# A change to a kernel

A Trainium2 kernel in Tile. Each change is traced through the code before it is run; then its result is given, and at the end why.

## The inputs

From the reference program:

~~~python
D_MODEL = 2048
BATCH = 1
SEQ = 256
DEPTH = 1
HEAD_DIM = 128
N_HEADS_TOTAL = D_MODEL // HEAD_DIM
N_HEADS_A = N_HEADS_TOTAL // 2
N_HEADS_B = N_HEADS_TOTAL - N_HEADS_A
DIFF_QK_DIM = HEAD_DIM // 2
WIDTH_A = N_HEADS_A * HEAD_DIM
WIDTH_B = N_HEADS_B * HEAD_DIM
MIX_WIDTH = WIDTH_A + WIDTH_B
IN_PROJ_WIDTH = 3 * WIDTH_A + 3 * WIDTH_B
DILATED_PATTERNS = ((128, 1), (512, 4), (2048, 16))
D_FF = -(-8 * D_MODEL // (3 * 256)) * 256
ROPE_THETA = 10000.0
RMS_EPS = 1e-6
Q_BLOCK = 128
CHUNK = 64
ROPE_THETA_2 = 500000.0
N_MEM = 256
EPS = 1e-6
MLA_HEADS = 8
MLA_NOPE = 128
MLA_ROPE = 64
MLA_V = 128
MLA_Q_LORA = 512
MLA_KV_LORA = 256
DSA_HEADS = 8
DSA_HEAD_DIM = 128
DSA_ROT = DSA_HEAD_DIM // 4
IDX_HEADS = 16
IDX_DIM = 64
IDX_ROT = IDX_DIM // 4
TOPK_MAX = 256
X_HEADS = 4
X_HEAD_DIM = 128
D_FF_2 = 4 * D_MODEL
MIX_WIDTH_2 = MLA_HEADS * MLA_V + DSA_HEADS * DSA_HEAD_DIM
D_IN = int(sum(IN_SPLITS))
_drawn_inputs = setup_inputs
def setup_inputs(seed=0):
    out = dict(first_inputs(seed))
    for name, value in second_inputs(seed + 1).items():
        if name != "x":
            out[name + "_2"] = value
    return out
def setup_inputs(seed=0):
    import zlib
    import numpy as np
    out = dict(_drawn_inputs(seed))
    spreads = {}
    factors = {'g_out_a': 2.715,
     'lambda_q1': 2.81,
     'lambda_k1': 8.0,
     'lambda_q2': 8.0,
     'g_subln_b': 3.432,
     'g_mix_2': 2.994,
     'g_cq_2': 8.0,
     'g_ckv_2': 8.0,
     'g_cross_2': 8.0,
     'g_mem_2': 8.0,
     'g_mlp_2': 9.739,
     'g_final_2': 7.868}
    for name, (base, spread) in spreads.items():
        noise = np.random.default_rng([zlib.crc32(name.encode()), seed]).standard_normal(out[name].shape)
        drawn = base * np.exp(spread * noise) if base else spread * noise
        out[name] = __import__('jax').numpy.asarray(drawn.astype(out[name].dtype))
    for name, factor in factors.items():
        out[name] = (out[name] * factor).astype(out[name].dtype)
    return out
~~~

## The kernel

This version passes the check below. Parts that the changes do not touch are left out, as marked.

~~~python
import math
from collections import deque
from contextlib import ExitStack, nullcontext
import numpy as np
import concourse.bass as bass
import concourse.tile as tile
from concourse import mybir
from concourse._compat import with_exitstack
F32 = mybir.dt.float32
F32R = mybir.dt.float32r
I32 = mybir.dt.int32
AF = mybir.ActivationFunctionType
ALU = mybir.AluOpType
AX = mybir.AxisListType
PSUM = bass.MemoryType.PSUM
D = 2048
OFF4 = 100
EPS = 1e-6
NEG = -1e30
LOW = -3e38
ADD, SUB, MUL, MAX, MIN = ALU.add, ALU.subtract, ALU.mult, ALU.max, ALU.min
# ... lines 22 to 29 stand in the diff
            per = max(1, 1024 // w)
            self.pieces = [list(range(a, min(a + per, nk))) for a in range(0, nk, per)]
        else:
            self.pieces = [None]
class Stream:
    def __init__(self, tc, rawp, hip, lop, bufs, ahead):
        self.tc, self.nc, self.rawp, self.hip, self.lop = tc, tc.nc, rawp, hip, lop
        self.items, self.flat = [], []
        self.loaded = self.split = self.held = 0
        self.bufs, self.ahead = bufs, ahead
    def add(self, item):
        item.pos = len(self.items)
        self.items.append(item)
        self.flat += [(item, i) for i in range(len(item.pieces))]
        item.last = len(self.flat) - 1
        return item
    def load(self):
        while self.held < self.bufs and self.loaded < len(self.items):
            it = self.items[self.loaded]
            self.loaded += 1
            self.held += 1
            it.raw = self.rawp.tile([128, it.nk, it.w], F32, name="raw")
            for dst, src in it.loads:
                self.nc.sync.dma_start(dst(it.raw), src)
    def upto(self, n):
        nc = self.nc
        self.load()
        while self.split < min(n, len(self.flat)):
            item, i = self.flat[self.split]
            if item.pos >= self.loaded:
# ... lines 60 to 66 stand in the diff
                continue
            ks = item.pieces[i]
            a, b = ks[0], ks[-1] + 1
            hi = self.hip.tile([128, b - a, item.w], F32R, name="hi")
            lo = self.lop.tile([128, b - a, item.w], F32R, name="lo")
            nc.scalar.copy(hi, item.raw[:, a:b])
            nc.vector.tensor_tensor(lo, item.raw[:, a:b], hi.bitcast(F32), op=SUB)
            for k in ks:
                item.parts.append((item.kts[k], hi[:, k - a], lo[:, k - a]))
            if i == len(item.pieces) - 1:
                self.held -= 1
                self.load()
    def use(self, item):
        self.upto(item.last + 1)
        assert len(item.parts) == item.nk
        self.upto(item.last + 1 + self.ahead)
        return item.parts
class Unit:
    def __init__(self, items, halves):
        self.items, self.halves = items, halves
@with_exitstack
def fused_blocks_kernel(ctx: ExitStack, tc: tile.TileContext, io, out):
    nc = tc.nc
    V, A, G, T = nc.vector, nc.scalar, nc.gpsimd, nc.tensor
    cst = ctx.enter_context(tc.tile_pool(name="cst", bufs=1))
    big = ctx.enter_context(tc.tile_pool(name="big", bufs=12))
    rawp = ctx.enter_context(tc.tile_pool(name="rawp", bufs=4))
    hip = ctx.enter_context(tc.tile_pool(name="hip", bufs=5))
    lop = ctx.enter_context(tc.tile_pool(name="lop", bufs=5))
    scr = ctx.enter_context(tc.tile_pool(name="scr", bufs=2))
    sml = ctx.enter_context(tc.tile_pool(name="sml", bufs=4))
    accp = ctx.enter_context(tc.tile_pool(name="accp", bufs=4, space=PSUM))
    mip = ctx.enter_context(tc.tile_pool(name="mip", bufs=4, space=PSUM))
    def b8(shape, name, dt=F32):
        return big.tile(shape, dt, name=name, tag="b8")
    def sc2(shape, name, dt=F32):
        return scr.tile(shape, dt, name=name, tag="s2", bufs=6)
    def sc1(shape, name):
        return scr.tile(shape, F32, name=name, tag="s1", bufs=7)
    def sm(n, name):
        return sml.tile([128, n], F32, name=name, tag="sm", bufs=24)
    def bank():
        return mip.tile([128, 512], F32, name="mi")
    S = Stream(tc, rawp, hip, lop, 4, 4)
    OFF1 = 200
    OFF2 = 200
    OFF3 = 200
    def wsrc(w, r0, nk, c0, n):
        return w[r0:r0 + 128 * nk, c0:c0 + n].rearrange("(k p) n -> p k n", p=128)
    def witem(w, kt0, nk, cols, kbase=0):
        wd = sum(n for _, n in cols)
        loads, o = [], 0
        for c0, n in cols:
# ... lines 120 to 122 left out
    def unit(w, k0, k1, cols, between=None):
        wd = sum(n for _, n in cols)
        step = min(2 if wd > 512 else 4, k1 - k0)
        items = []
        for kt in range(k0, k1, step):
            items.append(S.add(witem(w, kt, min(step, k1 - kt), cols)))
            if between:
                for it in between.pop(0) if between else []:
                    S.add(it)
        halves = [(a, min(512, wd - a)) for a in range(0, wd, 512)]
        return Unit(items, halves)
    def spread(extra, n):
        q, r = divmod(len(extra), n)
        res, i = [], 0
        for j in range(n):
            m = q + (1 if j < r else 0)
            res.append(extra[i:i + m])
# ... lines 140 to 170 stand in the diff
    for p in range(last + 1):
        n = -(-PANELS[p] // 2)
# ... lines 173 to 183 stand in the diff
        k0 = i * 8
        k1 = k0 + ffw[i][1] // 128
        return [unit(w, k0, k1, [(c * 1024, 1024)]) for c in range(2)]
    exf = spread(ada_gtf[1], 16)
    for i, (c0, n) in enumerate(ffw):
        u_gate.append(unit(io["w_gate"], 0, 16, [(c0, n)], exf[i * 4:i * 4 + 4]))
        if i:
            u_down.append(plan_down(io["w_down"], i - 1))
        u_up.append(unit(io["w_up"], 0, 16, [(c0, n)]))
    u_down.append(plan_down(io["w_down"], 5))
    w2 = io["w_in_2"]
    u2_c = unit(w2, 0, 16, [(0, 832), (4928, 80)])
    u2_qi = unit(w2, 0, 16, [(3904, 1024)])
    u2_q = unit(w2, 0, 16, [(832, 1024)])
    u2_k = unit(w2, 0, 16, [(1856, 1024)])
    u2_v = unit(w2, 0, 16, [(2880, 1024)])
    u2_qb = [unit(io["w_qb_2"], 0, 4, [(c, min(1024, 1536 - c))]) for c in (0, 1024)]
    u2_kvb = [unit(io["w_kvb_2"], 0, 2, [(c * 1024, 1024)]) for c in range(2)]
    u2_out = {h: [unit(io["w_out_2"], 8 * h, 8 * h + 8, [(c * 1024, 1024)]) for c in range(2)] for h in (1, 0)}
    u_mk = unit(io["w_k_cross_2"], 0, 16, [(0, 512)])
    u_xq = unit(io["w_q_cross_2"], 0, 16, [(0, 512)])
    u_mv = unit(io["w_v_cross_2"], 0, 16, [(0, 512)])
    u_xo = [unit(io["w_o_cross_2"], 0, 4, [(c * 1024, 1024)]) for c in range(2)]
    u_up2, u_down2 = [], []
    for i in range(8):
# ... lines 209 to 215 stand in the diff
            try:
                next(side[0])
                return
            except StopIteration:
                side.popleft()
    def drain(until=None):
# ... lines 222 to 227 stand in the diff
        for i, item in enumerate(u.items):
            parts = S.use(item)
            for c0, n in u.halves:
                for kt, wh, wl in parts:
                    first = kt == u.items[0].kts[0]
                    last = kt == u.items[-1].kts[-1]
                    for t in range(2):
                        if (c0, t) not in ps:
                            ps[c0, t] = accp.tile([128, 512], F32, name="acc")
                        p = ps[c0, t][:, :n]
                        T.matmul(p, xh(kt, t), wh[:, c0:c0 + n], start=first, stop=False)
                        T.matmul(p, xh(kt, t), wl[:, c0:c0 + n], start=False, stop=False)
                        T.matmul(p, xl(kt, t), wh[:, c0:c0 + n], start=False, stop=last)
                        debt[0] += rate
                        while debt[0] >= 1:
                            debt[0] -= 1
                            pump()
                if i == ni - 1:
                    for t in range(2):
                        evac(c0, n, t, ps[c0, t][:, :n])
            if pre and i in pre:
# ... lines 249 to 270 stand in the diff
    G.memset(mhalf, -0.5)
    def rstd_of(ss, n, width, name="rstd", pool=None):
        m = sm(n, name + "m")
        V.tensor_scalar(m, ss, 1.0 / width, EPS, op0=MUL, op1=ADD)
# ... lines 275 to 280 stand in the diff
    A.activation(sil, pt[:, :16], AF.Silu)
# ... lines 282 to 304 stand in the diff
        V.tensor_scalar(cb[:, 0:16], cb[:, 0:16], 1.0, None, op0=ADD)
        V.tensor_scalar(cb[:, 119:120], cb[:, 119:120], 1.0 - (0.8 - 0.6), None, op0=MUL)
        yield
        pf = sc2([4, 128], "pf")
        V.tensor_copy(pf, pi)
        ps = bank()
        T.transpose(ps[:, :4], pf, ident[:4, :4])
        pc = sm(4, "pc")
        V.tensor_copy(pc, ps[:, :4])
        ang = sc2([128, 192], "ang")
        for i in range(2):
            V.tensor_scalar(ang[:, i * 64:(i + 1) * 64], inv[:, :64], pc[:, i:i + 1], None, op0=MUL)
            V.tensor_scalar(ang[:, 128 + i * 32:160 + i * 32], inv[:, 64:], pc[:, 2 + i:3 + i], None, op0=MUL)
        yield
# ... lines 319 to 332 left out
        A.activation(kk, ang, AF.Sin, scale=0.5)
        V.tensor_tensor(kk, kk, kk, op=MUL)
# ... lines 335 to 339 left out
        V.tensor_reduce(ls, pr, axis=AX.X, op=ADD)
# ... lines 341 to 345 left out
    gmix, gcross, gmem, gmlp = (cb[:, 48 + 16 * i:64 + 16 * i] for i in range(4))
# ... lines 347 to 350 left out
        ps = bank()
# ... lines 352 to 354 left out
    P = [b8([128, 2, 1024], f"p{u}") for u in range(6)]
    def mod_parts(hi, lo, src, kts, gs, bs):
        for i in range(0, len(kts), 2):
            ps = bank()
            m = min(2, len(kts) - i)
            for j in range(m):
                kt = kts[i + j]
                for t in range(2):
                    T.transpose(ps[:, j * 256 + t * 128:j * 256 + (t + 1) * 128],
                                src[t][:, kt * 128:(kt + 1) * 128], ident)
            tm = sc2([128, 2, 256], "tm")
            for j in range(m):
                A.activation(tm[:, j], ps[:, j * 256:(j + 1) * 256], AF.Identity,
                             scale=gs(i + j), bias=bs(i + j))
            A.copy(hi[:, i:i + m], tm[:, :m])
            V.tensor_tensor(lo[:, i:i + m], tm[:, :m], hi[:, i:i + m].bitcast(F32), op=SUB)
    def gain_parts(hi, lo, ps, w, g):
        A.activation(hi, ps, AF.Copy, scale=g)
        V.scalar_tensor_tensor(lo, ps, g, hi.bitcast(F32), op0=MUL, op1=SUB)
    hpan = {}
    def panel(p):
        n, k = PANELS[p], kp[p]
        st = pan[p][0]
        ps = columns(st, 0, n)
        gs = sm(n, "gs")
        bs = sm(n, "bs")
        V.tensor_tensor(gs, ps[:, 0:n], bsc[:, k:k + n], op=ADD)
        V.tensor_tensor(gs, gs, gpa[:, k:k + n], op=MUL)
        ps = columns(st, 1, n)
        V.tensor_tensor(bs, ps[:, 0:n], bsh[:, k:k + n], op=ADD)
        if n <= 4:
            h = b8([128, 2, n, 256], "hpan", F32R)
            hi, lo = h[:, 0], h[:, 1]
        else:
            hi, lo = (b8([128, n, 256], "hpan", F32R) for _ in range(2))
# ... lines 390 to 395 stand in the diff
        off, step = tab
        cs = sincos[:, 0, off:off + w * step:step][:, None, :].to_broadcast([128, n, w])
        sn = sincos[:, 1, off:off + w * step:step][:, None, :].to_broadcast([128, n, w])
        for a, b in views:
            t1 = sc2([128, n, w], "rt1")
            t2 = sc2([128, n, w], "rt2")
            G.tensor_tensor(t1, b, sn, op=MUL)
            G.tensor_tensor(t2, a, sn, op=MUL)
            V.tensor_tensor(a, a, cs, op=MUL)
            V.tensor_tensor(b, b, cs, op=MUL)
            V.tensor_tensor(a, a, t1, op=SUB)
            V.tensor_tensor(b, b, t2, op=ADD)
# ... lines 408 to 412 left out
    def softmax(ps, bias, scale, den, tag="u"):
# ... lines 414 to 422 left out
        ps = bank()
# ... lines 424 to 429 left out
        ps = bank()
# ... lines 431 to 435 left out
        st = [dict() for _ in range(n)]
# ... lines 437 to 460 left out
    def score2(ps, qT, kT, start=True, stop=True):
        T.matmul(ps[:, 0:128], qT[:, 0:128], kT[:, 0:128], start=start, stop=stop)
        T.matmul(ps[:, 128:384], qT[:, 128:256], kT[:, 0:256], start=start, stop=stop)
    def tr_pair(srcs):
        ps = bank()
        for j, s in enumerate(srcs):
            T.transpose(ps[:, j * 128:(j + 1) * 128], s, ident)
        return ps
# ... lines 469 to 474 left out
    def attn_a():
# ... lines 476 to 487 left out
        def s2(h, st):
            st["pT"] = p_transpose(st["u"])
        def s3(h, st):
# ... lines 491 to 500 left out
    def attn_b():
# ... lines 502 to 527 left out
        def s2(h, st):
            st["pT"] = p_transpose(st["u"])
        def s3(h, st):
# ... lines 531 to 546 left out
    def lh(hi, lo, k0=0):
        return (lambda kt, t: hi[:, kt - k0, t * 128:(t + 1) * 128],
                lambda kt, t: lo[:, kt - k0, t * 128:(t + 1) * 128])
    ga, gb = attn_a(), attn_b()
    for p in range(last + 1):
        for u in range(6):
            def evac(c0, n, t, ps, u=u, p=p):
                dst = P[u][:, t, c0:c0 + n]
                if p == 0:
                    A.copy(dst, ps)
                else:
                    V.tensor_tensor(dst, ps, dst, op=ADD)
# ... lines 559 to 566 left out
    drain()
    mxA = [b8([128, 8, 256], f"mxA{i}", F32R) for i in range(2)]
    for _ in mix_parts(lambda h, t: P[0][:, t, h * 128:(h + 1) * 128], gouta, *mxA):
# ... lines 570 to 572 left out
    xh, xl = lh(*mxA)
    for c in range(2):
        def evac(c0, n, t, ps, c=c):
            A.copy(y[t][:, c * 1024 + c0:c * 1024 + c0 + n], ps)
        gemm(u_out[0][c], xh, xl, evac)
    drain()
    mxB = [b8([128, 8, 256], f"mxB{i}", F32R) for i in range(2)]
    for _ in mix_parts(lambda h, t: P[3][:, t, (h % 2) * 512 + (h // 2) * 128:(h % 2) * 512 + (h // 2) * 128 + 128],
                       gsub, *mxB):
# ... lines 582 to 585 left out
    def bcast_gate(st, c0, row_g, name):
        assert st["left"] == 0
        g = b8([128, D], name)
        G.dma_start(g, row_g.to_broadcast([128, D]))
        acc = st["acc"]
        acc = acc[:, 0]
        for j in range(4):
            br = sc2([1, 512], "brow")
            G.dma_start(br, io["b_ada"][:, c0 + j * 512:c0 + (j + 1) * 512])
            a = acc[0:1, j * 512:(j + 1) * 512]
            V.tensor_tensor(a, a, br, op=ADD)
        yield
        for j in range(4):
            ps = bank()
            T.matmul(ps, ones, acc[:, j * 512:(j + 1) * 512], start=True, stop=True)
            V.tensor_tensor(g[:, j * 512:(j + 1) * 512], ps, g[:, j * 512:(j + 1) * 512], op=MUL)
# ... lines 602 to 639 stand in the diff
        V.tensor_tensor(gs, ps[:, :16], bscf, op=ADD)
# ... lines 641 to 662 stand in the diff
    def hid_parts(i, nk):
        hid[i] = [b8([128, 8, 256], f"hid{j}", F32R) for j in range(2)]
        for k in range(0, nk, 2):
            ps = tr_pair([gh[i][:, t, (k + j) * 128:(k + j + 1) * 128] for j in range(2) for t in range(2)])
            h = hid[i][0][:, k:k + 2].rearrange("p a b -> p (a b)")
            A.copy(h, ps)
            V.tensor_tensor(hid[i][1][:, k:k + 2].rearrange("p a b -> p (a b)"), ps, h.bitcast(F32), op=SUB)
            yield
    def down(units, i, evac_of):
        xh, xl = lh(hid[i][0], hid[i][1], i * 8)
        for c in range(2):
            gemm(units[c], xh, xl, evac_of(c))
    def z_evac(i):
        def of(c):
            def evac(c0, n, t, ps):
                a = c * 1024 + c0
                dst = z[t][:, a:a + n]
                if i == 0:
                    A.copy(dst, ps)
# ... lines 682 to 688 stand in the diff
    for i, (f0, fn) in enumerate(ffw):
        gh[i] = b8([128, 2, 1024], "gh")
        def evac(c0, n, t, ps, i=i):
            A.activation(gh[i][:, t, c0:c0 + n], ps, AF.Silu)
        gemm(u_gate[i], hx, hl_, evac)
        drain()
        if i:
            down(u_down[i - 1], i - 1, z_evac(i - 1))
        def evac(c0, n, t, ps, i=i):
            d = gh[i][:, t, c0:c0 + n]
            V.tensor_tensor(d, ps, d, op=MUL)
        gemm(u_up[i], hx, hl_, evac)
        side.append(hid_parts(i, fn // 128))
# ... lines 702 to 710 stand in the diff
            for j in range(2):
                k = i + j
# ... lines 713 to 726 stand in the diff
    qi = b8([128, 2, 1024], "qi")
    T2 = 128
    cT = [b8([128, 6, 256], f"cT{j}", F32R) for j in range(2)]
    rc = sml.tile([128, 2, 2], F32, name="rc", bufs=1)
    kkT = sc2([128, 512], "kkT")
    krT, kiT = kkT[:, 0:256], kkT[:, 256:512]
    sco = sc1([128, 384], "sco")
    wi = sml.tile([128, 2, 16], F32, name="wi", bufs=1)
    def c_prep():
        ss = sm(4, "ssc").rearrange("p (m t) -> p m t", m=2)
        for t in range(2):
            square_sum(cq[:, t, 0:512], ss[:, 0, t:t + 1])
            square_sum(cq[:, t, 512:768], ss[:, 1, t:t + 1])
        for i, wd in enumerate((512, 256)):
# ... lines 741 to 761 left out
        ps = tr_pair([kd[:, t, a] for a in range(2) for t in range(2)])
# ... lines 763 to 767 left out
    drain()
# ... lines 769 to 792 left out
        V.tensor_tensor(sco, sco, b_chk, op=ADD)
# ... lines 794 to 807 left out
    drain()
# ... lines 809 to 816 left out
    drain()
    def qb_evac(base):
        def evac(c0, n, t, ps):
            a = base + c0
            for j in range(2):
                lo_, hi_ = max(a, j * 768), min(a + n, (j + 1) * 768)
                if lo_ < hi_:
                    A.activation(qm[j][:, t, lo_ - j * 768:hi_ - j * 768], ps[:, lo_ - a:hi_ - a], AF.Copy,
                                 scale=rc[:, 0, t:t + 1])
        return evac
    def dsa():
# ... lines 828 to 838 left out
        def s2(h, st):
            st["pT"] = p_transpose(st["u"])
        def s3(h, st):
# ... lines 842 to 852 left out
    for c in range(2):
        def evac(c0, n, t, ps, c=c):
            A.activation(kv[c][:, t, c0:c0 + n], ps, AF.Copy, scale=rc[:, 1, t:t + 1])
        gemm(u2_kvb[c], cx, cl, evac)
    drain()
# ... lines 858 to 860 left out
    def mla():
# ... lines 862 to 889 left out
        def s2(h, st):
            st["pT"] = p_transpose(st["u"])
        def s3(h, st):
# ... lines 893 to 896 left out
    def x_evac(c):
        def evac(c0, n, t, ps):
            a = c * 1024 + c0
            V.tensor_tensor(x[t][:, a:a + n], ps, x[t][:, a:a + n], op=ADD)
        return evac
    m2B = [b8([128, 8, 256], f"m2B{i}", F32R) for i in range(2)]
    for _ in mix_parts(lambda h, t: qd[:, t, h * 128:(h + 1) * 128], None, *m2B):
        pass
    side.append(mla())
    for c in range(2):
        gemm(u2_out[1][c], *lh(*m2B, 8), x_evac(c))
    drain()
    m2A = [b8([128, 8, 256], f"m2A{i}", F32R) for i in range(2)]
    for _ in mix_parts(lambda h, t: qm[h // 4][:, t, (h % 4) * 192:(h % 4) * 192 + 128], None, *m2A):
# ... lines 911 to 924 stand in the diff
    def mem_prep():
        for half in range(2):
            mt = b8([128, 2, 1024], "memrow")
            G.dma_start(mt, io["mem_2"][0, :, half * 1024:(half + 1) * 1024].rearrange("(t p) n -> p t n", p=128))
            for t in range(2):
                square_sum(mt[:, t], ssm4[:, t * 2 + half:t * 2 + half + 1])
            yield
            for i in range(0, 8, 2):
                ps = tr_pair([mt[:, t, (i + j) * 128:(i + j + 1) * 128] for j in range(2) for t in range(2)])
                for j in range(2):
                    gain_parts(memT[half][0][:, i + j], memT[half][1][:, i + j], ps[:, j * 256:(j + 1) * 256], 256,
                               gmem[:, half * 8 + i + j:half * 8 + i + j + 1])
                yield
        s2 = sm(2, "s2")
        V.tensor_reduce(s2, ssm4.rearrange("p (t h) -> p t h", h=2), axis=AX.X, op=ADD)
        m = sm(2, "mm")
        V.tensor_scalar(m, s2, 1.0 / D, EPS, op0=MUL, op1=ADD)
# ... lines 942 to 948 stand in the diff
    kvm = b8([128, 2, 1024], "kvm")
    kmT = kvm[:, 0].rearrange("p (h m) -> p h m", h=4)
    vm = kvm[:, 1].rearrange("p (t n) -> p t n", t=2)
    hT = new_hT("hc")
    side.append(x_parts(hT, gcross))
    mh, ml = (lambda kt, t: memT[kt // 8][0][:, kt % 8, t * 128:(t + 1) * 128],
              lambda kt, t: memT[kt // 8][1][:, kt % 8, t * 128:(t + 1) * 128])
    def evac(c0, n, t, ps):
        A.activation(vm[:, t], ps, AF.Copy, scale=rmem[:, t:t + 1])
    gemm(u_mk, mh, ml, evac)
    drain()
    rcx = rstd4(ssc, "rcx")
    def km_parts():
        for hh in range(0, 4, 2):
            ps = tr_pair([vm[:, t, (hh + j) * 128:(hh + j + 1) * 128] for j in range(2) for t in range(2)])
            V.tensor_copy(kmT[:, hh:hh + 2].rearrange("p a b -> p (a b)"), ps)
            yield
    side.append(km_parts())
# ... lines 967 to 973 stand in the diff
        sc = 128 ** -0.5
        def s0(h, st):
            c = slice(h * 128, (h + 1) * 128)
            ps = bank()
            for t in range(2):
                T.transpose(ps[:, t * 128:(t + 1) * 128], xq[:, t, c], ident)
            st["q"] = sc2([128, 256], "qk")
            A.copy(st["q"], ps[:, :256])
        def s1(h, st):
            ps = bank()
            for t in range(2):
                T.matmul(ps[:, t * 256:(t + 1) * 256], st["q"][:, t * 128:(t + 1) * 128], kmT[:, h],
                         start=True, stop=True)
            m = sm(2, "mx")
# ... lines 988 to 994 left out
        def s2(h, st):
# ... lines 996 to 998 left out
        def s3(h, st):
            c = slice(h * 128, (h + 1) * 128)
            ps = bank()
            for t in range(2):
                for k in range(2):
                    T.matmul(ps[:, t * 128:(t + 1) * 128], st["pT"][:, (t * 2 + k) * 128:(t * 2 + k + 1) * 128],
                             vm[:, k, c], start=(k == 0), stop=(k == 1))
            plain_out(ps, st["den"], [xq[:, t, c] for t in range(2)])
        yield from pipeline(4, [s0, s1, s2, s3], (0, 1, 2, 6))
    side.append(cross())
    def evac(c0, n, t, ps):
        A.activation(vm[:, t], ps, AF.Copy, scale=rmem[:, t:t + 1])
    gemm(u_mv, mh, ml, evac, rate=0.25)
    drain()
    oT = [b8([128, 4, 256], f"oT{j}", F32R) for j in range(2)]
    for h in range(0, 4, 2):
        ps = tr_pair([xq[:, t, (h + j) * 128:(h + j + 1) * 128] for j in range(2) for t in range(2)])
# ... lines 1016 to 1037 stand in the diff
        if i:
# ... lines 1039 to 1052 stand in the diff
    d = s[:, None] - s[None, :]
    cnt = ((d >= 0) & (d <= 128)).astype(np.float64)
    cnt += (d >= 0) & (d % 4 == 0)
    cnt += (d >= 0) & (d % 16 == 0)
    dil = np.where(cnt > 0, np.log(np.maximum(cnt, 1)) * 128 ** 0.5, NEG)
    cau = np.where(d >= 0, 0.0, NEG)
    chk = np.where(s[None, :] // 64 <= s[:, None] // 64, 0.0, NEG)
    rows = [ident]
    for b in (dil, cau, chk):
        rows.append(np.concatenate([b[:128, :128], b[128:]], axis=1))
    for theta, half in ((10000.0, 64), (500000.0, 32)):
        e = -np.arange(half, dtype=np.float32) / np.float32(half)
        rows.append(np.broadcast_to(theta ** e.astype(np.float64), (128, half)))
    return np.ascontiguousarray(np.concatenate(rows, axis=1).astype(np.float32))
def kernel(**inputs):
# ... lines 1068 to 1093 left out
    io = {n: nc.dram_tensor(n, v.shape, _mybir.dt.from_np(v.dtype), kind="ExternalInput").ap()
# ... lines 1095 to 1100 left out
~~~

## The check

Each version is built for the chip and then run in the instruction-level simulator with its race detector on. The run must end, and the outputs must be finite and agree with the reference within bounds. A version can fail by a data race, a semaphore race, a deadlock, NaN or inf, wrong values, a read of memory that it has not written, or a refusal by the build. The simulator fills memory that was never written with NaN and refuses most reads of bytes that still belong to an earlier tile. Tile gives a tile its slot at its first write; tiles of one tag take their slots in the order in which the code first writes them, while other ready work may be reordered; a deadlock over slots is found when the kernel is built.

## Change 1, to the kernel above

~~~diff
--- before.py
+++ after.py
@@ -22,8 +22,8 @@
 def prio(tc, off):
     return tc.high_priority(off) if off else nullcontext()
 class Item:
-    def __init__(self, loads, nk, w, kts=None, fold=None):
-        self.loads, self.nk, self.w, self.kts, self.fold = loads, nk, w, kts, fold
+    def __init__(self, loads, nk, w, kts=None, fold=None, prio=0):
+        self.loads, self.nk, self.w, self.kts, self.fold, self.prio = loads, nk, w, kts, fold, prio
         self.raw = None
         self.parts = []
         if fold is None:
@@ -60,7 +60,7 @@
                 return
             self.split += 1
             if item.fold is not None:
-                with prio(self.tc, -OFF4):
+                with prio(self.tc, item.prio):
                     item.fold(item.raw)
                 self.held -= 1
                 self.load()
@@ -140,31 +140,33 @@
             i += m
         return res
     sil = cst.tile([128, 16], F32, name="sil")
-    def folds(dests, n):
-        st = {"acc": None, "left": 16 * len(dests)}
+    def folds(dests, n, prio=0):
+        st = {"acc": None, "left": 16}
         items = []
-        nk = min(8, 2048 // n)
-        for d, c0 in enumerate(dests):
-            for kt in range(0, 16, nk):
-                m = min(nk, 16 - kt)
-                def fold(raw, d=d, kt=kt, m=m):
-                    if st["acc"] is None:
-                        st["acc"] = b8([128, len(dests), n], "ada")
-                    acc = st["acc"][:, d]
-                    st["left"] -= m
-                    for k in range(m):
-                        s = sil[:, kt + k:kt + k + 1]
-                        if kt + k == 0:
-                            V.tensor_scalar(acc, raw[:, k], s, None, op0=MUL)
-                        else:
-                            V.scalar_tensor_tensor(acc, raw[:, k], s, acc, op0=MUL, op1=ADD)
-                items.append(Item([(lambda raw: raw, wsrc(io["w_ada"], kt * 128, m, c0, n))], m, n, fold=fold))
+        m = len(dests)
+        nk = max(1, 2048 // (m * n))
+        for kt in range(0, 16, nk):
+            def fold(raw, kt=kt):
+                if st["acc"] is None:
+                    st["acc"] = b8([128, m, n], "ada")
+                acc = st["acc"].rearrange("p m n -> p (m n)")
+                st["left"] -= nk
+                for k in range(nk):
+                    s = sil[:, kt + k:kt + k + 1]
+                    if kt + k == 0:
+                        V.tensor_scalar(acc, raw[:, k], s, None, op0=MUL)
+                    else:
+                        V.scalar_tensor_tensor(acc, raw[:, k], s, acc, op0=MUL, op1=ADD)
+            items.append(Item([(lambda raw, d=d: raw[:, :, d * n:d * n + n], wsrc(io["w_ada"], kt * 128, nk, c0, n))
+                               for d, c0 in enumerate(dests)], nk, m * n, fold=fold, prio=prio))
         return st, items
     PANELS = (4, 6, 6)
     kp = [sum(PANELS[:p]) for p in range(len(PANELS) + 1)]
     last = len(PANELS) - 1
     pan = [folds([D + kp[p] * 128, kp[p] * 128], PANELS[p] * 128) for p in range(last + 1)]
-    ada_gta, ada_scf, ada_shf, ada_gtf = (folds([i * D], D) for i in (2, 4, 3, 5))
+    ada_gta, ada_scf, ada_shf, ada_gtf = (folds([i * D], D, -OFF4) for i in (2, 4, 3, 5))
+    EARLY = 16
+    late = ada_gta[1] + ada_scf[1] + ada_shf[1]
     for it in pan[0][1]:
         S.add(it)
     u_in = []
@@ -173,11 +175,12 @@
         if p < last:
             ex = spread(pan[p + 1][1], 6 * n - 3) + [[]] * 3
         else:
-            ex = spread(ada_gta[1], 6 * n)
+            ex = spread(late[:EARLY], 6 * n)
         u_in.append([unit(io["w_in"], kp[p], kp[p + 1], [(u * 1024, 1024)], ex[u * n:u * n + n]) for u in range(6)])
-    ex = spread(ada_scf[1] + ada_shf[1], 15) + [[]]
-    u_out = [[unit(io["w_out"], 8 * h, 8 * h + 8, [(c * 1024, 1024)], ex[h * 8 + c * 4:h * 8 + c * 4 + 4])
-              for c in range(2)] for h in range(2)]
+    ex = spread(late[EARLY:], 15) + [[]]
+    u_out = [[unit(io["w_out"], 8 * h, 8 * h + 8, [(c, n)], ex[e:e + 4 * n // 1024]) for c, n, e in cuts]
+             for h, cuts in enumerate((((0, 1024, 0), (1024, 1024, 4)),
+                                       ((0, 1024, 8), (1024, 512, 12), (1536, 512, 14))))]
     ffw = [(i * 1024, min(1024, 5632 - i * 1024)) for i in range(6)]
     u_gate, u_up, u_down = [], [], []
     def plan_down(w, i):
@@ -209,7 +212,7 @@
         u_up2.append(unit(io["w_up_2"], 0, 16, [(i * 1024, 1024)]))
         if i:
             u_down2.append([unit(io["w_down_2"], (i - 1) * 8, i * 8, [(c * 1024, 1024)]) for c in range(2)])
-    u_down2.append([unit(io["w_down_2"], 56, 64, [(c * 1024, 1024)]) for c in range(2)])
+    u_down2.append([unit(io["w_down_2"], 56, 64, [(c, n)]) for c, n in ((0, 1024), (1024, 512), (1536, 512))])
     side = deque()
     def pump():
         while side:
@@ -222,6 +225,20 @@
         while side and (until is None or until in side):
             pump()
     debt = [0.0]
+    def gemm_rows(u, xh, xl, evac):
+        parts = []
+        for item in u.items:
+            S.upto(item.last + 1)
+            parts += item.parts
+        for t in range(2):
+            for c0, n in u.halves:
+                p = accp.tile([128, 512], F32, name="acc")[:, :n]
+                for i, (kt, wh, wl) in enumerate(parts):
+                    T.matmul(p, xh(kt, t), wh[:, c0:c0 + n], start=(i == 0), stop=False)
+                    T.matmul(p, xh(kt, t), wl[:, c0:c0 + n], start=False, stop=False)
+                    T.matmul(p, xl(kt, t), wh[:, c0:c0 + n], start=False, stop=(i == len(parts) - 1))
+                evac(c0, n, t, p)
+        S.upto(u.items[-1].last + 1 + S.ahead)
     def gemm(u, xh, xl, evac, rate=1.0, pre=None):
         ps = {}
         ni = len(u.items)
@@ -249,22 +266,13 @@
                 pre[i]()
     CW = 128 + 3 * 384 + 96
     consts = cst.tile([128, CW], F32, name="consts")
-    A.dma_start(consts[:, 0:128], io["consts"][:, 0:128])
     va = sc2([64, 128], "va")
-    A.dma_start(va, io["vecs_a"])
+    nc.sync.dma_start(va, io["vecs_a"])
+    nc.sync.dma_start(consts[:, 0:128], io["consts"][:, 0:128])
     ident = consts[:, 0:128]
     b_dil, b_cau, b_chk = (consts[:, 128 + i * 384:128 + (i + 1) * 384] for i in range(3))
     inv = consts[:, 128 + 3 * 384:]
     xs = [b8([128, D], f"xs{t}") for t in range(2)]
-    for t in range(2):
-        A.dma_start(xs[t], io["x"][0, t * 128:(t + 1) * 128])
-    A.dma_start(consts[:, 128:], io["consts"][:, 128:])
-    vb = sc2([120, 128], "vb")
-    A.dma_start(vb, io["vecs_b"])
-    pi = sc2([4, 128], "pi", I32)
-    A.dma_start(pi, io["pos"])
-    lamv = sc2([128, 256], "lamv")
-    A.dma_start(lamv, io["lam"].to_broadcast([128, 256]))
     ones = cst.tile([128, 128], F32, name="ones")
     G.memset(ones, 1.0)
     mhalf = cst.tile([128, 8], F32, name="mhalf")
@@ -275,6 +283,8 @@
         r = pool.tile([128, n], F32, name=name) if pool else sm(n, name)
         G.tensor_tensor(r, m, mhalf[:, :n], op=ALU.pow)
         return r
+    warm = sm(1, "warm")
+    A.activation(warm, mhalf[:, 0:1], AF.Silu)
     pt = bank()
     T.transpose(pt[:, :64], va, ident[:64, :64])
     ca = cst.tile([128, 64], F32, name="ca")
@@ -282,23 +292,25 @@
     V.tensor_copy(ca, pt[:, :64])
     gpa, bsc, bsh = ca[:, 16:32], ca[:, 32:48], ca[:, 48:64]
     V.tensor_scalar(bsc, bsc, 1.0, None, op0=ADD)
+    S.load()
+    for t in range(2):
+        nc.sync.dma_start(xs[t], io["x"][0, t * 128:(t + 1) * 128])
     def square_sum(src, acc, junk=None):
         if junk is None:
             junk = sc2([128, 1024], "junk", mybir.dt.bfloat16)[:, :src.shape[-1]]
         A.activation(junk, src, AF.Square, accum_out=acc)
-    ssx = sm(4, "ssx")
-    for t in range(2):
-        for j in range(2):
-            square_sum(xs[t][:, j * 1024:(j + 1) * 1024], ssx[:, t * 2 + j:t * 2 + j + 1])
-    ssx2 = sm(2, "ssx2")
-    V.tensor_reduce(ssx2, ssx.rearrange("p (t j) -> p t j", t=2), axis=AX.X, op=ADD)
-    rx = rstd_of(ssx2, 2, D)
-    for t in range(2):
-        V.tensor_scalar(xs[t], xs[t], rx[:, t:t + 1], None, op0=MUL)
     cb = cst.tile([128, 120], F32, name="cb")
     sincos = cst.tile([128, 2, 192], F32, name="sincos")
     neglam = cst.tile([128, 1], F32, name="neglam")
     def setup_rest():
+        A.dma_start(consts[:, 128:], io["consts"][:, 128:])
+        vb = sc2([120, 128], "vb")
+        A.dma_start(vb, io["vecs_b"])
+        pi = sc2([4, 128], "pi", I32)
+        A.dma_start(pi, io["pos"])
+        lamv = sc2([128, 256], "lamv")
+        A.dma_start(lamv, io["lam"].to_broadcast([128, 256]))
+        yield
         ps = bank()
         T.transpose(ps[:, :120], vb, ident[:120, :120])
         V.tensor_copy(cb, ps[:, :120])
@@ -390,6 +402,15 @@
         mod_parts(hi, lo, xs, [k + i for i in range(n)], lambda i: gs[:, i:i + 1], lambda i: bs[:, i:i + 1])
         hpan[p] = hi, lo
     S.upto(len(pan[0][1]))
+    ssx = sm(4, "ssx")
+    for t in range(2):
+        for j in range(2):
+            square_sum(xs[t][:, j * 1024:(j + 1) * 1024], ssx[:, t * 2 + j:t * 2 + j + 1])
+    ssx2 = sm(2, "ssx2")
+    V.tensor_reduce(ssx2, ssx.rearrange("p (t j) -> p t j", t=2), axis=AX.X, op=ADD)
+    rx = rstd_of(ssx2, 2, D)
+    for t in range(2):
+        V.tensor_scalar(xs[t], xs[t], rx[:, t:t + 1], None, op0=MUL)
     panel(0)
     side.append(setup_rest())
     def rope_ops(views, tab, t0, w, n):
@@ -602,38 +623,38 @@
             yield
         st["g"] = g
     side.append(bcast_gate(ada_gta[0], 2 * D, io["g_post_attn"], "gta"))
-    sso = sml.tile([128, 2, 4], F32, name="sso", bufs=1)
+    def row_stats(name):
+        return [sml.tile([128, 4], F32, name=f"{name}{t}", bufs=1) for t in range(2)]
+    sso = row_stats("sso")
     xh, xl = lh(*mxB, 8)
-    for c in range(2):
+    for i, c in enumerate((0, 1024, 1536)):
         def evac(c0, n, t, ps, c=c):
-            a = c * 1024 + c0
+            a = c + c0
             with prio(tc, OFF2):
                 V.tensor_tensor(y[t][:, a:a + n], ps, y[t][:, a:a + n], op=ADD)
-                square_sum(y[t][:, a:a + n], sso[:, t, a // 512:a // 512 + 1])
+                square_sum(y[t][:, a:a + n], sso[t][:, a // 512:a // 512 + 1])
                 V.tensor_tensor(y[t][:, a:a + n], y[t][:, a:a + n], ada_gta[0]["g"][:, a:a + n], op=MUL)
-        gemm(u_out[1][c], xh, xl, evac)
-    drain()
-    def post_norm(ssq, yy):
-        s2 = sm(2, "pns")
-        V.tensor_reduce(s2, ssq, axis=AX.X, op=ADD)
-        r = rstd_of(s2, 2, D, "rpn")
-        ssn = sm(4, "ssn").rearrange("p (m t) -> p m t", m=2)
-        for j in range(2):
-            for t in range(2):
-                c = slice(j * 1024, (j + 1) * 1024)
-                V.scalar_tensor_tensor(x[t][:, c], yy[t][:, c], r[:, t:t + 1], x[t][:, c], op0=MUL, op1=ADD)
-                square_sum(x[t][:, c], ssn[:, t, j:j + 1])
-        s3 = sm(2, "pns3")
-        V.tensor_reduce(s3, ssn, axis=AX.X, op=ADD)
-        return rstd_of(s3, 2, D, "rpn2", pool=cst)
-    def ffn_prep(hT):
-        r2 = post_norm(sso, y)
-        yield
+        if i == 2:
+            drain()
+        (gemm_rows if i == 2 else gemm)(u_out[1][i], xh, xl, evac)
+    def post_norm(ssq, yy, t):
+        s2 = sm(1, "pns")
+        V.tensor_reduce(s2, ssq[t], axis=AX.X, op=ADD)
+        r = rstd_of(s2, 1, D, "rpn")
+        ssn = sm(2, "ssn")
         for j in range(2):
             c = slice(j * 1024, (j + 1) * 1024)
-            A.activation(y[0][:, c], x[0][:, c], AF.Copy, scale=r2[:, 0:1])
-            V.tensor_scalar(y[1][:, c], x[1][:, c], r2[:, 1:2], None, op0=MUL)
-        yield
+            V.scalar_tensor_tensor(x[t][:, c], yy[t][:, c], r, x[t][:, c], op0=MUL, op1=ADD)
+            square_sum(x[t][:, c], ssn[:, j:j + 1])
+        s3 = sm(1, "pns3")
+        V.tensor_reduce(s3, ssn, axis=AX.X, op=ADD)
+        return rstd_of(s3, 1, D, "rpn2", pool=cst)
+    def tr_row(src, k, t):
+        return tr_pair([src[t][:, (k + j) * 128:(k + j + 1) * 128] for j in range(4)]).rearrange(
+            "p (j n) -> p j n", j=4)
+    def part(hT, k, t):
+        return [h[k // 8][:, k % 8:k % 8 + 4, t * 128:(t + 1) * 128] for h in hT]
+    def ffn_mod():
         gs = sml.tile([128, 16], F32, name="gsf", bufs=1)
         bs = sml.tile([128, 16], F32, name="bsf", bufs=1)
         ps = columns(ada_scf[0], 0, 16)
@@ -641,22 +662,32 @@
         V.tensor_tensor(gs, gs, gpf, op=MUL)
         ps = columns(ada_shf[0], 0, 16)
         V.tensor_tensor(bs, ps[:, :16], bshf, op=ADD)
-        yield
-        for i in range(0, 16, 2):
-            mod_parts(hT[0][i // 8][:, i % 8:i % 8 + 2], hT[1][i // 8][:, i % 8:i % 8 + 2], y, [i, i + 1],
-                      lambda j, i=i: gs[:, i + j:i + j + 1], lambda j, i=i: bs[:, i + j:i + j + 1])
-            yield
+        return gs, bs
+    def ffn_prep(hT, gs, bs, t):
+        r2 = post_norm(sso, y, t)
+        for j in range(2):
+            c = slice(j * 1024, (j + 1) * 1024)
+            V.tensor_scalar(y[t][:, c], x[t][:, c], r2, None, op0=MUL)
+        for k in range(0, 16, 4):
+            ps = tr_row(y, k, t)
+            tm = sc2([128, 4, 128], "tm")
+            for j in range(4):
+                A.activation(tm[:, j], ps[:, j], AF.Identity, scale=gs[:, k + j:k + j + 1], bias=bs[:, k + j:k + j + 1])
+            hi, lo = part(hT, k, t)
+            A.copy(hi, tm)
+            V.tensor_tensor(lo, tm, hi.bitcast(F32), op=SUB)
     def lh2(hT):
         return (lambda kt, t: hT[0][kt // 8][:, kt % 8, t * 128:(t + 1) * 128],
                 lambda kt, t: hT[1][kt // 8][:, kt % 8, t * 128:(t + 1) * 128])
     def new_hT(name):
         return [[b8([128, 8, 256], f"{name}{i}{j}", F32R) for j in range(2)] for i in range(2)]
     hT = new_hT("hf")
+    mod = ffn_mod()
     with prio(tc, OFF1):
-        for _ in ffn_prep(hT):
-            pass
+        for t in range(2):
+            ffn_prep(hT, *mod, t)
     z = [b8([128, D], f"z{t}") for t in range(2)]
-    ssz = sml.tile([128, 2, 4], F32, name="ssz", bufs=1)
+    ssz = row_stats("ssz")
     hx, hl_ = lh2(hT)
     gh = {}
     hid = {}
@@ -682,7 +713,7 @@
                 else:
                     V.tensor_tensor(dst, ps, dst, op=ADD)
                 if i == 5:
-                    square_sum(dst, ssz[:, t, a // 512:a // 512 + 1])
+                    square_sum(dst, ssz[t][:, a // 512:a // 512 + 1])
                     V.tensor_tensor(dst, dst, ada_gtf[0]["g"][:, a:a + n], op=MUL)
             return evac
         return of
@@ -702,9 +733,9 @@
     drain()
     for _ in bcast_gate(ada_gtf[0], 5 * D, io["g_post_ffn"], "gtf"):
         pass
-    down(u_down[5], 5, z_evac(5))
-    with prio(tc, OFF3):
-        r2x = post_norm(ssz, z)
+    xh, xl = lh(hid[5][0], hid[5][1], 40)
+    gemm(u_down[5][0], xh, xl, z_evac(5)(0))
+    gemm_rows(u_down[5][1], xh, xl, z_evac(5)(1))
     def x_parts(hT, g):
         for i in range(0, 16, 2):
             ps = tr_pair([x[t][:, (i + j) * 128:(i + j + 1) * 128] for j in range(2) for t in range(2)])
@@ -713,14 +744,22 @@
                 gain_parts(hT[0][k // 8][:, k % 8], hT[1][k // 8][:, k % 8], ps[:, j * 256:(j + 1) * 256], 256,
                            g[:, k:k + 1])
             yield
+    def x_row(hT, g, t):
+        for k in range(0, 16, 4):
+            ps = tr_row(x, k, t)
+            hi, lo = part(hT, k, t)
+            for j in range(4):
+                gain_parts(hi[:, j], lo[:, j], ps[:, j], 128, g[:, k + j:k + j + 1])
     hT = new_hT("h2")
+    r2x = []
     with prio(tc, OFF3):
-        for _ in x_parts(hT, gmix):
-            pass
+        for t in range(2):
+            r2x.append(post_norm(ssz, z, t))
+            x_row(hT, gmix, t)
     hx, hl_ = lh2(hT)
     def proj_evac(dst):
         def evac(c0, n, t, ps):
-            A.activation(dst[:, t, c0:c0 + n], ps, AF.Copy, scale=r2x[:, t:t + 1])
+            A.activation(dst[:, t, c0:c0 + n], ps, AF.Copy, scale=r2x[t])
         return evac
     cq = b8([128, 2, 1024], "cq")
     gemm(u2_c, hx, hl_, proj_evac(cq))
@@ -911,14 +950,17 @@
         pass
     def x_stats_evac(c, ssq):
         def evac(c0, n, t, ps):
-            a = c * 1024 + c0
+            a = int(c * 1024) + c0
             V.tensor_tensor(x[t][:, a:a + n], ps, x[t][:, a:a + n], op=ADD)
-            square_sum(x[t][:, a:a + n], ssq[:, t, a // 512:a // 512 + 1])
+            square_sum(x[t][:, a:a + n], ssq[t][:, a // 512:a // 512 + 1])
         return evac
     def rstd4(ssq, name):
-        s2 = sm(2, "r4")
-        V.tensor_reduce(s2, ssq, axis=AX.X, op=ADD)
-        return rstd_of(s2, 2, D, name, pool=cst)
+        r = []
+        for t in range(2):
+            s2 = sm(1, "r4")
+            V.tensor_reduce(s2, ssq[t], axis=AX.X, op=ADD)
+            r.append(rstd_of(s2, 1, D, name, pool=cst))
+        return r
     memT = [[b8([128, 8, 256], f"mem{i}{j}", F32R) for j in range(2)] for i in range(2)]
     ssm4 = sml.tile([128, 4], F32, name="ssm4", bufs=1)
     rmem = sml.tile([128, 2], F32, name="rmem", bufs=1)
@@ -942,7 +984,7 @@
         G.tensor_tensor(rmem, m, mhalf[:, :2], op=ALU.pow)
         yield
     side.append(mem_prep())
-    ssc = sml.tile([128, 2, 4], F32, name="ssc4", bufs=1)
+    ssc = row_stats("ssc4")
     for c in range(2):
         gemm(u2_out[0][c], *lh(*m2A), x_stats_evac(c, ssc))
     drain()
@@ -967,7 +1009,7 @@
     hx, hl_ = lh2(hT)
     xq = b8([128, 2, 512], "xq")
     def evac(c0, n, t, ps):
-        A.activation(xq[:, t, c0:c0 + n], ps, AF.Copy, scale=rcx[:, t:t + 1])
+        A.activation(xq[:, t, c0:c0 + n], ps, AF.Copy, scale=rcx[t])
     gemm(u_xq, hx, hl_, evac)
     drain()
     def cross():
@@ -1016,22 +1058,23 @@
         hi = oT[0][:, h:h + 2].rearrange("p a b -> p (a b)")
         A.copy(hi, ps)
         V.tensor_tensor(oT[1][:, h:h + 2].rearrange("p a b -> p (a b)"), ps, hi.bitcast(F32), op=SUB)
-    ssm = sml.tile([128, 2, 4], F32, name="ssm", bufs=1)
-    for c in range(2):
-        gemm(u_xo[c], *lh(*oT), x_stats_evac(c, ssm))
+    ssm = row_stats("ssm")
+    gemm(u_xo[0], *lh(*oT), x_stats_evac(0, ssm))
+    gemm_rows(u_xo[1], *lh(*oT), x_stats_evac(1, ssm))
+    hT = new_hT("hm")
+    with prio(tc, OFF3):
+        for t in range(2):
+            x_row(hT, gmlp, t)
     rmx = rstd4(ssm, "rmx")
-    hT = new_hT("hm")
-    for _ in x_parts(hT, gmlp):
-        pass
     hx, hl_ = lh2(hT)
-    ssf = sml.tile([128, 2, 4], F32, name="ssf", bufs=1)
+    ssf = row_stats("ssf")
     gfin = b8([128, D], "gfin")
     G.dma_start(gfin, io["g_final_2"].to_broadcast([128, D]))
     for i in range(8):
         gh[i] = b8([128, 2, 1024], "gh2")
         def evac(c0, n, t, ps, i=i):
             d = gh[i][:, t, c0:c0 + n]
-            A.activation(d, ps, AF.Relu, scale=rmx[:, t:t + 1])
+            A.activation(d, ps, AF.Relu, scale=rmx[t])
             G.tensor_tensor(d, d, d, op=MUL)
         gemm(u_up2[i], hx, hl_, evac)
         drain()
@@ -1039,14 +1082,24 @@
             down(u_down2[i - 1], i - 1, x_evac)
         side.append(hid_parts(i, 8))
     drain()
-    down(u_down2[7], 7, lambda c: x_stats_evac(c, ssf))
+    o = [b8([128, D], f"o{t}") for t in range(2)]
+    def last_evac(c):
+        stats = x_stats_evac(c, ssf)
+        def evac(c0, n, t, ps):
+            a = int(c * 1024) + c0
+            stats(c0, n, t, ps)
+            V.tensor_tensor(o[t][:, a:a + n], x[t][:, a:a + n], gfin[:, a:a + n], op=MUL)
+        return evac
+    xh, xl = lh(hid[7][0], hid[7][1], 56)
+    for i, c in enumerate((0, 1, 1.5)):
+        (gemm_rows if i == 2 else gemm)(u_down2[7][i], xh, xl, last_evac(c))
     rf = rstd4(ssf, "rf")
-    for j in range(2):
-        for t in range(2):
-            c = slice(j * 1024, (j + 1) * 1024)
-            o = b8([128, 1024], "o")
-            V.scalar_tensor_tensor(o, x[t][:, c], rf[:, t:t + 1], gfin[:, c], op0=MUL, op1=MUL)
-            nc.sync.dma_start(out[0, t * 128:(t + 1) * 128, c], o)
+    for t in range(2):
+        a, b = slice(0, 1024), slice(1024, D)
+        V.tensor_scalar(o[t][:, a], o[t][:, a], rf[t], None, op0=MUL)
+        nc.sync.dma_start(out[0, t * 128:(t + 1) * 128, a], o[t][:, a])
+        A.activation(o[t][:, b], o[t][:, b], AF.Copy, scale=rf[t])
+        A.dma_start(out[0, t * 128:(t + 1) * 128, b], o[t][:, b])
 def _consts():
     ident = np.eye(128, dtype=np.float32)
     s = np.arange(256)
~~~

### Trace

1. The hunks in order.
   - `Item` gains `prio`; a fold runs under `prio(self.tc, item.prio)`.
   - `folds` merges its destinations into one raw tile `[128, nk, m*n]` and one accumulator.
   - `late`/`EARLY` reslice the fold items. `u_out[1]` gets three cuts, and `u_down2[7]` gets three units.
   - `gemm_rows` is new: tags `acc`, `hi`, `lo`.
   - Set-up DMAs move to `nc.sync` or into `setup_rest`. `warm` is new, and the `ssx` block moves after `S.upto`.
   - The `[128, 2, 4]` statistics become per-row tiles from `row_stats`.
   - `post_norm`, `ffn_prep` and `rstd4` become per row, with `cst` tiles of width 1. `x_row`, `tr_row` and `part` are new.
   - The tail allocates two `o` tiles in tag `b8` and scales them on two engines.

2. Does `folds` still cover all 16 row blocks? For panel 0, m=2 and n=512, so `nk = max(1, 2048 // (m * n))` is 2: eight items, raw `[128,2,1024]`. For panels 1 and 2, m*n=1536 and nk=1: 16 items. For the D-wide folds nk=1: 16 items. `left` starts at 16 and drops by nk, reaching 0 each time. The largest raw tile is 2048 fp32, 8 KiB, as before. Trip kt=0 takes the `tensor_scalar` write at k=0; the middle trip kt=8 and the last trip kt=14 (or 15) accumulate. Each load lambda binds `d=d`, and the two loads fill columns 0..n and n..2n, all that the fold reads. The parameter named `prio` hides the helper only inside `folds`, which does not call it. This closes.

3. Are fold items lost or late? `late` has 48 items. The first 16 are `ada_gta[1]`, spread over 18 lists of the last panel. The other 32 go to 15 lists plus an empty one. The `u_out` slices are `ex[0:4]`, `[4:8]`, `[8:12]`, `[12:14]`, `[14:16]`. A 512-wide unit over eight kt has step 4, so two items and two lists. All of `ada_shf` is therefore folded before the last item of `u_out[1][2]`, and `ffn_mod` is called after that.

4. Can `gemm_rows` hold all its weights? It collects every part before its first matmul, so all pieces live together in `hip` and `lop`, five slots each. `u_out[1][2]`: two items, w=512, per=2, four pieces. `u_down[5][1]`: kt 40..43, w=1024, four pieces. `u_xo[1]`: four. `u_down2[7][2]`: four. Four of five fit, and the look-ahead `S.upto(... + S.ahead)` is traced after the matmuls. Each `acc` tile is evacuated in turn, first matmul `start=(i == 0)`, last `stop` at the end, one bank each. No deadlock over these tags.

5. Does the moved set-up read before writing? `va` and `consts[:, 0:128]` are loaded before the transpose of `va`. `mhalf` is filled by `G.memset(mhalf, -0.5)` before `warm` reads it. `xs` is loaded after `S.load()`, and its statistics and scaling are traced before `panel(0)`. `vb`, `pi`, `lamv` and the rest of `consts` are loaded at the head of `setup_rest`, ahead of their uses there. Part of the angle code is left out, but its inputs are loaded first. This closes.

6. `row_stats` uses `name=f"{name}{t}", bufs=1`, so each row has its own name and slot. Each 512-column evacuation writes one column: for `sso`, a = 0, 512, 1024, 1536 give columns 0 to 3. `post_norm` reduces `ssq[t]` after all four. The `1.5` cut gives `int(1536.0) + 0`, an integer. This closes.

7. What slots do the new per-row reciprocals take? `rstd_of` has `r = pool.tile([128, n], F32, name=name) if pool else sm(n, name)`, and `cst` has `bufs=1`. Tiles without an explicit tag share by name. The printed code confirms this: `name="acc"` is asked for at two places and for every unit, and `accp` has four banks. So a second `cst` tile of one name gets the first one's single slot, and its first write must wait until the first tile's last reader is done.

8. Is that harmless in the attention `post_norm`? For t=0, `rpn2` is read by two `tensor_scalar` on `y[0]` and is then finished. For t=1 the slot is reused. The earlier tile's release depends on nothing later, so this one closes.

9. Now the second use: `r2x.append(post_norm(ssz, z, t))` for t=0 and t=1, both with `return rstd_of(s3, 1, D, "rpn2", pool=cst)`. `r2x[0]` takes the slot. Its readers are `A.activation(dst[:, t, c0:c0 + n], ps, AF.Copy, scale=r2x[t])` at t=0 in `u2_c` and in every later projection evacuated with `proj_evac`. `r2x[1]` cannot be written until the last of those. The old code made one `[128, 2]` tile here, so two live `rpn2` tiles never met.

10. Can the later projections finish without `r2x[1]`? `x_row` does not use `r2x`, so `h2` is built and the matmuls of `u2_c` run. Its width is 912, with halves 512 and 400, so four `acc` banks: (0,0), (0,1), (512,0), (512,1). The t=0 banks are evacuated with `r2x[0]`. The t=1 banks wait for `r2x[1]`. The next projection to be evacuated wants four more banks and has two: (0,0) and (0,1), first written in code order. Its (512,0) then needs a bank: its own (0,0) is not complete before the last item, and that item's pieces need `hip` and `lop` slots, which the earlier pieces hold until their matmuls into (512,0) are done. So `r2x[0]` is never read for the last time, `r2x[1]` is never written, and the `u2_c` banks are never freed.

11. Does the exact set of projections matter? Only lines 764 to 816 would show every later use of `proj_evac`, and most are left out. The uses of `gemm(u2_c, hx, hl_, proj_evac(cq))` and the definition for a general `dst` are printed, and `u2_qi`, `u2_q`, `u2_k` and `u2_v` are units over the same 16 kt of `w_in_2`. Were `u2_c` the only user, its second half at t=0 would still come after (0,1) in evacuation order, which alone might pass. The next site does not depend on unseen lines.

12. `rmx = rstd4(ssm, "rmx")` makes two tiles named `rmx` in `cst` and keeps both in a list. `A.activation(d, ps, AF.Relu, scale=rmx[t])` reads `rmx[0]` in all eight `u_up2` trips. In trip i=0, two t=1 banks stay unread until `rmx[1]` exists; `rmx[1]` waits for the t=0 read of trip 7; trip 7 needs banks, and trip 1 already finds only two of four. This cycle is fully in printed lines.

13. The others: `rcx` is read once per row in `xq`, t=0 then t=1, so its reuse can complete; `rf` likewise, in row order at the tail. The tail's `o` tiles are two `b8` slots first written after earlier users can finish, and `x`, `gfin`, `hid[7]` and `o` make seven of twelve. `V.tensor_scalar` and `A.activation` there write SBUF tiles with a `[128,1]` scale, which is legal.

14. Weighing: data coverage, weight slots and set-up order close. The one-slot `cst` tag holding two live row factors is a cycle on every schedule, at `rmx` certainly and at `rpn2` very probably earlier. Since it is a wait over slots, it should be met while the kernel is built, before any value is computed. The forecast is a deadlock.

Verdict before the run: it deadlocks (chance of passing: 6 in 100).

### Result

The version deadlocked.

~~~text
DeadlockException: Deadlock detected!
Tile rpn2_9270 (needed by I-9271, InstTensorTensor from kernel.py::284) is waiting for a slot of tag 'rpn2' (without tag= or offset=, a tile's tag is its name) of pool 'cst' (bufs=1); all of that tag's slots are held by rpn2_9199.
Tile hi_9618 (needed by I-9620, InstTensorCopy from kernel.py::72) is waiting for a slot of tag 'hi' (without tag= or offset=, a tile's tag is its name) of pool 'hip' (bufs=5); all of that tag's slots are held by hi_9535, hi_9539, hi_9569, hi_9573, hi_9614.
Tile acc_9680 (needed by I-9681, InstMatmult from kernel.py::255) is waiting for a slot of tag 'acc' (without tag= or offset=, a tile's tag is its name) of pool 'accp' (bufs=4); all of that tag's slots are held by acc_9340, acc_9354, acc_9624, acc_9643.
Tile raw_9622 (needed by I-9623, InstDMACopy from kernel.py::53) is waiting for a slot of tag 'raw' (without tag= or offset=, a tile's tag is its name) of pool 'rawp' (bufs=4); all of that tag's slots are held by raw_9475, raw_9509, raw_9543, raw_9577.
If the tiles on a line above must be live at the same time, raise bufs= for their tag or give some of them another tag.
  line 1150, in kernel: with _tile.TileContext(nc) as tc:
~~~

## Trying a fix

Steps 7, 9 and 10 found it: rpn2_9270 is r2x[1], rpn2_9199 is r2x[0], on the one slot of cst; the two older acc tiles held are likely the unread t=1 banks. Step 12 gives the same slip at rmx, so rstd_of needs two slots.

~~~diff
--- before.py
+++ after.py
@@ -281,5 +281,5 @@
         m = sm(n, name + "m")
         V.tensor_scalar(m, ss, 1.0 / width, EPS, op0=MUL, op1=ADD)
-        r = pool.tile([128, n], F32, name=name) if pool else sm(n, name)
+        r = pool.tile([128, n], F32, name=name, bufs=2) if pool else sm(n, name)
         G.tensor_tensor(r, m, mhalf[:, :n], op=ALU.pow)
         return r
~~~

Two slots let both rows of rpn2 and of rmx live together; the attention pair of rpn2 is finished before the second pair needs its slots. The same line serves rcx and rf. The four names gain one small slot each in cst, which a rough count of SBUF leaves room for. The remaining risk is a later fault in the cross block or the tail, which the first deadlock would have hidden. Chance of passing: 85 in 100.

The patched version passed the check.

The run confirms that a second slot in `rstd_of` ends the deadlock; the patched version was not run on a chip. The patch cures the fault and gives up no part of the change. A third `rpn2` tile still waits until one of the two slots is released, and "needs two slots" is one choice: a name per row would also do. That the `acc` tiles are the t=1 banks stays a guess.

## Why change 1 failed

A tile without `tag=` or `offset=` takes its name as its tag, as the message says, and a tag of `cst` has one slot unless the call gives its own `bufs=`. Tiles of one tag that must be live together need a slot each. The earlier kernel was protected by one two-column tile, read as `r2x[:, t:t + 1]`, so both row factors shared a single slot without waiting.

On a chip. The build stops while the instructions are being ordered, so no program exists and nothing reaches a chip.

The trace in hindsight. The forecast was right, and by the real cause. Steps 7, 9 and 10 decided it: one slot per name, two live row factors, then the bank shortage. The last clause of step 10 is too wide: only the t=1 banks of `u2_c` are never freed, since the t=0 banks are evacuated with `r2x[0]`.

Steps 9 and 10 rested on left-out lines for the projections after `u2_c`, as step 11 said. Step 13's "seven of twelve" also leans on the unprinted definition of `x`.

The second fault, `rmx` in step 12, was not shown by a run of its own, since the build stopped at the first. The patched version mends both with the same line.

To carry over. When a change splits one tile into per-row tiles made by a helper, check that tiles which must be live together differ in tag (in name, where neither `tag=` nor `offset=` is given), or that `bufs` covers them. Then follow the last reader of the first tile through the PSUM banks that wait on the second.
